# A change to a kernel

A Trainium2 kernel in raw Bass. Each change is traced through the code before it is run; then its result is given, and at the end why.

## The inputs

From the reference program:

~~~python
D_MODEL = 1024
BATCH = 1
SEQ = 256
DEPTH = 2
EPS = 1e-6
HEAD_DIM = 64
ATT_HEADS = 4
ATT_WIDTH = ATT_HEADS * HEAD_DIM
DILATED_PATTERNS = ((128, 1), (512, 4), (2048, 16))
ATT_BLOCK = 128
REL_BUCKETS = 32
REL_MAX_DISTANCE = 2048
GLA_HEADS = 4
GLA_DK = 64
GLA_DV = 128
GLA_RANK = 16
GLA_TAU = 16.0
GLA_CHUNK = 64
CONV_CH = 256
CONV_WIDTH = 3
MIX_WIDTH = ATT_WIDTH + GLA_HEADS * GLA_DV + CONV_CH
SPLIT_SIZES = (ATT_WIDTH, ATT_WIDTH, ATT_WIDTH,
               GLA_HEADS * GLA_DK, GLA_HEADS * GLA_DK,
               GLA_HEADS * GLA_DV, GLA_HEADS * GLA_DV,
               GLA_RANK,
               CONV_CH, CONV_CH, CONV_CH)
IN_COLS = 3 * ATT_WIDTH + 2 * GLA_HEADS * GLA_DK + 2 * GLA_HEADS * GLA_DV + GLA_RANK + 3 * CONV_CH
FFN_DENSE = 2816
N_EXPERTS = 8
TOP_K = 2
FFN_EXPERT = 3584
N_DENSE = (DEPTH + 1) // 2
N_MOE = DEPTH // 2
kernel_name = "hybrid_dilated_gla_shortconv_moe"
_drawn_inputs = setup_inputs
def setup_inputs(seed: int = 0) -> dict:
    key = jax.random.key(seed)
    ks = jax.random.split(key, 20)
    f32 = jnp.float32
    def nrm(k, shape, fan_in):
        return jax.random.normal(k, shape, f32) * fan_in ** -0.5
    def gain(k, shape):
        return 1.0 + 0.02 * jax.random.normal(k, shape, f32)
    return {
        "x": jax.random.normal(ks[0], (BATCH, SEQ, D_MODEL), f32),
        "w_mix_in": nrm(ks[1], (DEPTH, D_MODEL, IN_COLS), D_MODEL),
        "w_mix_out": nrm(ks[2], (DEPTH, MIX_WIDTH, D_MODEL), MIX_WIDTH),
        "g_mix": gain(ks[3], (DEPTH, D_MODEL)),
        "rel_bias": 0.2 * jax.random.normal(ks[4], (REL_BUCKETS, ATT_HEADS), f32),
        "gla_w_gate": nrm(ks[5], (DEPTH, GLA_RANK, GLA_HEADS * GLA_DK), GLA_RANK),
        "gla_b_gate": 0.1 * jax.random.normal(ks[6], (DEPTH, GLA_HEADS * GLA_DK), f32),
        "gla_g_norm": gain(ks[7], (DEPTH, GLA_DV)),
        "conv_w": nrm(ks[8], (DEPTH, CONV_WIDTH, CONV_CH), CONV_WIDTH),
        "g_ffn": gain(ks[9], (DEPTH, D_MODEL)),
        "ffn_w1": nrm(ks[10], (N_DENSE, D_MODEL, FFN_DENSE), D_MODEL),
        "ffn_w3": nrm(ks[11], (N_DENSE, D_MODEL, FFN_DENSE), D_MODEL),
        "ffn_w2": nrm(ks[12], (N_DENSE, FFN_DENSE, D_MODEL), FFN_DENSE),
        "moe_router": nrm(ks[13], (N_MOE, D_MODEL, N_EXPERTS), D_MODEL),
        "moe_w1": nrm(ks[14], (N_MOE, N_EXPERTS, D_MODEL, FFN_EXPERT), D_MODEL),
        "moe_w3": nrm(ks[15], (N_MOE, N_EXPERTS, D_MODEL, FFN_EXPERT), D_MODEL),
        "moe_w2": nrm(ks[16], (N_MOE, N_EXPERTS, FFN_EXPERT, D_MODEL), FFN_EXPERT),
        "g_final": gain(ks[17], (D_MODEL,)),
    }
def setup_inputs(seed=0):
    import zlib
    import numpy as np
    out = dict(_drawn_inputs(seed))
    spreads = {}
    factors = {}
    for name, (base, spread) in spreads.items():
        noise = np.random.default_rng([zlib.crc32(name.encode()), seed]).standard_normal(out[name].shape)
        drawn = base * np.exp(spread * noise) if base else spread * noise
        out[name] = __import__('jax').numpy.asarray(drawn.astype(out[name].dtype))
    for name, factor in factors.items():
        out[name] = (out[name] * factor).astype(out[name].dtype)
    return out
~~~

## The kernel

This version passes the check below. Parts that the changes do not touch are left out, as marked.

~~~python
from contextlib import ExitStack
import numpy as np
import concourse.bass as bass
from concourse import mybir
F32 = mybir.dt.float32
F32R = mybir.dt.float32r
I32 = mybir.dt.int32
U8 = mybir.dt.uint8
ALU = mybir.AluOpType
ACT = mybir.ActivationFunctionType
AX = mybir.AxisListType.X
ds = bass.ds
P = 128
D = 1024
SEQ = 256
NT = SEQ // P
KD = D // P
# ... lines 18 to 24 left out
EXPERTS = 8
F_DENSE = 2816
F_EXPERT = 3584
FC = 512
BLOCK = 2048
LEVELS = 7
GROUPS = 3
CAP = 32 * GROUPS
LIGHT = GROUPS - 1
# ... lines 34 to 36 left out
QUARTER = [256, 256, 256, 128]
STEPS = len(QUARTER)
# ... lines 39 to 69 left out
SLOTS = 6
RAW_FIXED = 3
K_ID, K_IOTA, K_DOWN = 0, P, 2 * P
K_SLOT = K_DOWN + 16
K_LEV = K_SLOT + GROUPS + 1
# ... lines 75 to 83 left out
def raw_plan():
    slot, use, before, count, last = {}, {}, {}, [0] * SLOTS, [None] * SLOTS
    for n in range(MOE0):
# ... lines 87 to 89 left out
        count[s] += 1
        use[n], last[s] = count[s], n
# ... lines 92 to 103 left out
def ring_plan():
    home, behind, arrival = {}, {}, {}
    held, count, quads = {}, {}, 0
# ... lines 107 to 115 left out
    while f < SWEEPS * PER_SWEEP:
        n = load_size(f)
        count[home[f]] = count.get(home[f], 0) + 1
        for b in range(n):
            arrival[f + b] = home[f], count[home[f]]
        f += n
    return home, behind, arrival
def shape_constants():
    c = np.zeros((P, K_COLS), np.float32)
    c[:, K_ID:K_ID + P] = np.eye(P)
    s, t = np.meshgrid(np.arange(P), np.arange(P), indexing="ij")
    masks = np.zeros((P, LEVELS * P), np.int32)
    for level in range(LEVELS):
        half = 1 << level
        mid = t // (2 * half) * (2 * half) + half
        between = np.where(t >= mid, (s >= mid) & (s <= t), (s > t) & (s < mid))
        c[:, K_LEV + level * P:K_LEV + (level + 1) * P] = between
        masks[:, level * P:(level + 1) * P] = (s // (2 * half) == t // (2 * half)) & (s < mid) & (t >= mid)
    c[:, K_LEV + 7 * P:K_LEV + 8 * P] = s > t
# ... lines 135 to 141 stand in the diff
    onehot = np.zeros((REL_BUCKETS + 1, 512), np.float32)
    dist = 255 - np.arange(512)
    exact = REL_BUCKETS // 2
    d = np.maximum(dist, 0)
    ratio = np.log(np.maximum(d, 1).astype(np.float32) / exact) / np.float32(np.log(REL_MAX_DISTANCE / exact))
    large = np.minimum(exact + (ratio * (REL_BUCKETS - exact)).astype(np.int32), REL_BUCKETS - 1)
    onehot[np.where(d < exact, d, large), np.arange(512)] = 1.0
    held = sum(((dist >= 0) & (dist % dil == 0) & (dist // dil <= win // dil)).astype(np.int32)
               for win, dil in DILATED_PATTERNS)
    onehot[REL_BUCKETS] = np.where(held > 0, np.log(np.maximum(held, 1)), FAR)
    return c, masks, onehot
def trunk(nc, x_in, w_mix_in, w_mix_out, g_mix, rel_bias, gla_w_gate, gla_b_gate, gla_g_norm, conv_w,
# ... lines 154 to 158 left out
    with ctx:
        at = [(nc.sbuf_base + 63) // 64 * 64]
        def place(name, cols, dt=F32, offset=None):
            size = 1 if dt == U8 else 4
            where = at[0] if offset is None else offset
            t = nc.alloc_sbuf_tensor_at(name, [P, cols], dt, offset=where)
            if offset is None:
                at[0] += (cols * size + 63) // 64 * 64
            return t
# ... lines 168 to 172 left out
        for i in range(SLOTS):
            to = w_at + 8 * BLOCK * ((i - MOE0) % SLOTS)
            whi.append(place(f"whi{i}", BLOCK, F32R, offset=to))
            wlo.append(place(f"wlo{i}", BLOCK, F32R, offset=to + 4 * BLOCK))
        at[0] = w_at + 8 * BLOCK * SLOTS
        x = place("x", NT * D)
        h_at = at[0]
        h = place("h", NT * D)
        f_at = at[0]
        f_hi = place("f_hi", KD * SEQ, F32R)
# ... lines 183 to 194 left out
        g_row = place("g_row", D)
        f_lo_at = at[0]
        f_lo = place("f_lo", KD * SEQ, F32R)
# ... lines 198 to 238 left out
        gT_at = at[0]
# ... lines 240 to 242 left out
        at[0] = ffn_arena
        at[0] += ARENA * 4 * BLOCK
        xe = [place("xe0", KD * CAP, offset=sums_at + 4 * 2 * NT * CAP), place("xe1", KD * CAP, offset=g_row_at)]
        gate_at = at[0]
        gate = [place(f"gate{i}", GROUPS * 256) for i in range(2)]
# ... lines 248 to 255 stand in the diff
        ones_r = place("ones_r", P, F32R, offset=masks_at)
        moe_end = at[0]
        ring_at = [raw_at, w_at, ffn_arena + 4 * BLOCK, w_at + 16 * BLOCK, w_at + 32 * BLOCK]
        ring = [place(f"ring{i}", 4 * BLOCK, offset=ring_at[i]) for i in range(QUADS)]
        ring.append(place("ring_end", 2 * BLOCK, offset=f_lo_at))
        assert max(mix_end, dense_end, moe_end) <= nc.sbuf_usable_end, (mix_end, dense_end, moe_end)
        xn = place("xn", NT * D, offset=f_at)
# ... lines 263 to 285 left out
        psum = ctx.enter_context(nc.psum_tensor("psum", [P, 8 * 512], F32))
        bank = [psum[:, 512 * i:512 * (i + 1)] for i in range(8)]
        bias_dram = nc.dram_tensor("bias_by_distance", [P, NH * 512], F32).ap()
        bias_once = nc.dram_tensor("bias_once", [NH, 512], F32).ap()
        fold_of = gate[1][0:2 * EXPERTS, PAIRS:PAIRS + FOLD]
        def logit_cols_of(t):
            return gate[1][0:2 * EXPERTS, 2 * P * (t + 1):2 * P * (t + 1) + P]
        def sem(name):
            return ctx.enter_context(nc.semaphore(name))
# ... lines 295 to 323 left out
        moe_used, e_silu, e_g, e_gT = (sem(n) for n in ("moe_used", "e_silu", "e_g", "e_gT"))
# ... lines 325 to 329 left out
        down_end, last_back = sem("down_end"), sem("last_back")
        last_full = [sem(f"last_full{i}") for i in range(2)]
        gains_ps, gains_sb, half_ready = sem("gains_ps"), sem("gains_sb"), sem("half_ready")
        y_sb, y_split, back_ps, added = (sem(n) for n in ("y_sb", "y_split", "back_ps", "added"))
# ... lines 334 to 338 left out
        def halves(tile_, i):
            return tile_.rearrange("p (n two h) -> p n two h", two=2, h=1 << i)
        def level_banks(n):
            o = 512 * (4, 2)[n % 2]
            return psum[:, o:o + 1024]
        def quarter(f, j, t):
            return f[:, 4 * j * SEQ:4 * (j + 1) * SEQ].rearrange("p (k s) -> p k s", k=4)[:, :, t * P:(t + 1) * P]
        def values_of(c0, c1):
            return psum[:, 5 * 512:7 * 512].rearrange("p (b c) -> p b c", b=2)[:, :, c0:c1]
# ... lines 348 to 350 left out
        def blocks_done(sweep, p, turn=0):
            return PER_EXPERT * turn + (RING + PER_SWEEP * sweep + 2 * 4 + p + 1)
        def y_count(sweep, e, turn=0):
            return turn + ((EXPERTS + 1) * sweep + e)
        def groups(sweep, p):
            return LIGHT if p in LIGHT_PLACES and sweep == 0 else GROUPS
        def banks(j, n):
            o = 3 * 512 * (j % 2)
# ... lines 359 to 371 stand in the diff
        def places_at(p):
            return 4 if p in PAIR_PLACES else 2
        def rows_at(p):
            return xe[1 - p % 2]
        def gathering(sweep, p):
            return (EXPERTS // 2 + 1) * sweep + (0 if p < 0 else (p + 3) // 2)
        def two_rows(first, n, i):
            two = psum[:, 512 * first:512 * (first + n)].rearrange("p (b c) -> p b c", b=n)[:, :, 0:4 * CAP]
            return two.rearrange("p b (k c) -> p b k c", k=2)[:, :, :, CAP * i:CAP * (i + 1)]
# ... lines 381 to 387 left out
        def _(sp):
            def fill(n, src, rows, cols, turn=0, per=0, uses=0):
# ... lines 390 to 392 left out
                until = None if before is None else sp.lower_val(per * turn + before + 1)
                load = sp.dma_start(dst, src)
                if until is not None:
# ... lines 396 to 399 left out
            def mixer(l):
                b = BASE[l]
                w = ktiles(w_mix_in[l])
                for i, (c, nc_, k, nk) in enumerate(MIX_IN):
# ... lines 404 to 408 left out
                for i, r in enumerate(OUT_ROWS):
                    fill(b + N_IN + i, ktiles(wo[r:r + 2 * P, :]), 2, D)
            def dense_chunk(c, turn):
                n = DENSE0 + 6 * c
                cols = ds(turn * FC + c * FC, FC)
                for i, w in enumerate((ffn_w1, ffn_w3)):
# ... lines 415 to 418 left out
                for k in range(2):
                    rows = ffn_w2[0][ds(turn * FC + (c * FC + 2 * P * k), 2 * P), :]
                    fill(n + 4 + k, ktiles(rows), 2, D, turn, 6)
            def front_done(f):
# ... lines 423 to 425 left out
                elif f < 4:
                    sp.wait_ge(lo_ready, MOE0 - 2 * (1 - f // 2))
                elif f < 8:
                    sp.wait_ge(block_used, MOE0 - SLOTS + f // 2 - 1)
                elif f < 12:
# ... lines 431 to 433 left out
            def load(f, src):
                n, (i, b) = load_size(f), ring_home[f]
                behind = ring_behind[f + n - 1]
                if behind is None:
                    front_done(f)
                    sp.dma_start(ring[i][:, BLOCK * b:BLOCK * (b + n)], src).then_inc(moe_full[i][b], 16)
                else:
                    sp.dma_start(ring[i][:, BLOCK * b:BLOCK * (b + n)], src
                                 ).wait_op(moe_used, RING + behind + 1, "sem-ge").then_inc(moe_full[i][b], 16)
            def load_up(f, who, j, some=None):
                some = some or range(8 if j < STEPS - 1 else 4)
                b = some.start
                while b < some.stop:
                    n, at_ = load_size(f + b), b % 4
# ... lines 448 to 458 left out
            def load_end(f, who):
                w = moe_w2[0][:, 8 * P * (STEPS - 1):].rearrange("e (p k) d -> p e k d", k=4)
                until = RING + ring_behind[f + 1] + 1
                for k, n, landed in ((0, 2, last_full[0]), (2, 1, last_full[1]), (3, 1, moe_full[QUADS][0])):
                    src = w[:, ds(who, 1), k:k + n].rearrange("p e k d -> p (e k d)")
                    sp.dma_start(ring[QUADS][:, D * k:D * (k + n)], src
                                 ).wait_op(moe_used, until, "sem-ge").then_inc(landed, 16)
# ... lines 466 to 494 left out
            for t in range(NT):
                sp.dma_start(x[:, t * D:(t + 1) * D], x_in[0, t * P:(t + 1) * P, :]).then_inc(x_loaded[t], 16)
# ... lines 497 to 510 left out
            count = sp.value_load(most_int[0:1, 0:1], min_val=0, max_val=SEQ)
# ... lines 512 to 516 left out
            sp.dma_start(out[0, 0:P, :], h[:, 0:D]).then_inc(stored, 16)
            sp.wait_ge(half_ready, 1)
            sp.dma_start(out[0, P:SEQ, 0:512], h[:, D:D + 512]).then_inc(stored, 16)
            sp.wait_ge(h_ready, 10)
            sp.dma_start(out[0, P:SEQ, 512:D], h[:, D + 512:2 * D]).then_inc(stored, 16)
            sp.wait_ge(stored, 16 * (NT + 1))
        @block.gpsimd
        def _(pool):
# ... lines 525 to 531 left out
            def bias_tiles(l):
                for i, (tile_, n) in enumerate(((bias0, P), (bias1, 2 * P))):
                    src = bass.AP(tensor=bias_dram.tensor, offset=255 - P * i, ap=[[NH * 512 - 1, P], [512, NH], [1, n]])
                    pool.dma_start(tile_[:].rearrange("p (h s) -> p h s", h=NH), src).then_inc(bias_loaded, 16)
# ... lines 536 to 580 left out
            pool.wait_ge(moe_used, blocks_done(0, PER_EXPERT * (EXPERTS - 2) + 27))
# ... lines 582 to 585 left out
            count = pool.value_load(most_int[0:1, 0:1], min_val=0, max_val=SEQ)
            with pool.If(count > CAP):
                pool.wait_ge(moe_used, blocks_done(SWEEPS - 1, PER_EXPERT * (EXPERTS - 2) + 27))
# ... lines 589 to 591 left out
        def _(act):
            def split(n, turn=0, per=0):
# ... lines 594 to 599 left out
                nc.scalar.copy(whi[w][:, 0:size], raw[s][:, 0:size]).then_inc(hi_ready, 1)
            def norm_squares(i, t):
                act.wait_ge(x_ready, 2 * (i - 1) + t + 1) if i else act.wait_ge(x_loaded[t], 16)
                to = h[:, t * D:(t + 1) * D] if i != 3 else psum[:, 512 * (0 if t else 6):512 * (2 if t else 8)]
# ... lines 604 to 606 left out
                nc.scalar.activation(ms[:, t:t + 1], sq[:, t:t + 1], ACT.Copy, scale=1.0 / D, bias=EPS).then_inc(means, 1)
            def turn_hi(i, t):
                for j in range(2):
                    act.wait_ge(hT_ps, 4 * i + 2 * t + j + 1)
                    nc.scalar.copy(quarter(f_hi, j, t), four(bank[2 * t + j])).then_inc(hT_hi, 1)
# ... lines 612 to 616 left out
            def mixer(l):
                b = BASE[l]
                act.wait_ge(gr_ps, l + 1)
                nc.scalar.copy(gr[:, 0:512], bank[4][:]).then_inc(gr_sb, 1)
# ... lines 621 to 623 left out
                nc.scalar.copy(av[:].rearrange("p (t c) -> p t c", t=NT), values_of(0, 256)).then_inc(av_sb, 1)
                split(b + 6)
                act.wait_ge(block_used, b + 4)
                nc.scalar.copy(gr[:, 512:1024], bank[7][:]).then_inc(gr_sb, 1)
# ... lines 628 to 631 left out
                nc.scalar.copy(glr[0:RANK, :], bank[2][0:RANK, 0:256]).then_inc(glr_sb, 1)
                act.wait_ge(block_used, b + 5)
                nc.scalar.copy(cin[:], bank[3][:]).then_inc(cin_sb, 1)
# ... lines 635 to 638 left out
                nc.scalar.copy(qT[:], bank[0][:]).then_inc(qk_sb, 1)
                act.wait_ge(block_used, b + 7)
                nc.scalar.copy(kT[:], bank[1][:]).then_inc(qk_sb, 1)
# ... lines 642 to 648 left out
                nc.scalar.copy(log_hi[:], log_a[:]).then_inc(log_cast, 1)
                act.wait_ge(gv_ps, l + 1)
                nc.scalar.copy(gv[:, 0:512], bank[5][:]).then_inc(gv_sb, 1)
# ... lines 652 to 660 left out
                nc.scalar.copy(gv[:, 512:1024], bank[6][:]).then_inc(gv_sb, 1)
# ... lines 662 to 675 left out
                nc.scalar.copy(gkT[:], bank[5][:]).then_inc(gqk_sb, 1)
                for j in range(3):
                    act.wait_ge(pT_ps, 3 * l + j + 1)
                    nc.scalar.copy(pT[:, 512 * j:512 * (j + 1)], bank[j][:]).then_inc(pT_sb, 1)
# ... lines 680 to 689 left out
                nc.scalar.copy(f_hi[:, 0:512], bank[0][:]).then_inc(mix_hi, 1)
                act.wait_ge(conv_sb, l + 1)
                nc.scalar.copy(f_hi[:, 512:1024], cy[:]).then_inc(mix_hi, 1)
# ... lines 693 to 713 left out
                if l:
                    act.wait_ge(logit_rows, 1)
                    nc.scalar.copy(logit_cols_of(0), bank[4][0:2 * EXPERTS, 0:P]).then_inc(logit_cols, 1)
# ... lines 717 to 726 left out
            def d_gT(c, t, turn=0, width=FC):
                act.wait_ge(gT_ps, 2 * turn + 2 * c + t + 1)
                nc.scalar.copy(gT_hi[t][:, 0:width], bank[2 * t][:, 0:width]).then_inc(gT_h, 1)
# ... lines 730 to 757 left out
            def silu(sweep, j, p, e, turn, n):
                act.wait_ge(moe_used, blocks_done(sweep, p + PER_EXPERT * e, turn))
                q = QUARTER[j]
                nc.scalar.activation(by_group(gate[j % 2][:], q, n), banks(j, n)[:, :, 0:q], ACT.Silu
                                     ).then_inc(e_silu, 1)
            def gathered(sweep, p):
                v = gathering(sweep, p)
                act.wait_ge(xe_ps, 2 * v + 1)
                if p <= 0:
                    nc.scalar.copy(rows_at(p + 1)[:, 0:4 * CAP], bank[3 if p < 0 else 0][:, 0:4 * CAP]).then_inc(xe_act, 1)
                    return
                for i in range(2):
                    to = rows_at(p + 1 + i)[:, 0:4 * CAP].rearrange("p (b k c) -> p b k c", b=2, k=2)
                    ins = nc.scalar.copy(to, two_rows(0, 2, i))
                ins.then_inc(xe_act, 1)
            def expert(sweep, e, turn=0, last=False):
                for j, p in enumerate((-1, 7, 19, 27)):
                    silu(sweep, j, p, e, turn, groups(sweep, e))
                    if last and sweep == 0 and j == 1:
                        act.wait_ge(gains_ps, 1)
                        for half in range(2):
# ... lines 779 to 795 stand in the diff
                    expert(sweep, e)
                expert(sweep, EXPERTS - 1, last=True)
            for t in range(NT):
                norm_squares(0, t)
            split(0)
# ... lines 801 to 804 left out
            nc.scalar.copy(setup_bias[0:NH, :], bank[4][0:NH, :]).then_inc(bias_sb, 1)
# ... lines 806 to 808 left out
            nc.scalar.copy(router_parts[:, :, 0, :], router_whole).then_inc(router_split, 1)
# ... lines 810 to 818 left out
            for t in range(NT):
                act.wait_ge(roots, 6 + t + 1)
                act.wait_ge(h_ready, 6 + t + 1)
                nc.scalar.activation(xn[:, t * D:(t + 1) * D], h[:, t * D:(t + 1) * D], ACT.Copy,
# ... lines 823 to 829 left out
            count = act.value_load(most_int[0:1, 0:1], min_val=0, max_val=SEQ)
            with act.If(count > CAP):
# ... lines 832 to 836 left out
        def _(dve):
# ... lines 838 to 848 left out
            def rest(dst, src, hi, sem_in, value, sem_out):
                dve.wait_ge(sem_in, value)
                nc.vector.tensor_tensor(dst, src, hi.bitcast(F32), ALU.subtract).then_inc(sem_out, 1)
            def norm_row(i, t):
                dve.wait_ge(roots, 2 * i + t + 1)
                if i == 0:
                    dve.wait_ge(g_ps, 1)
                    nc.vector.scalar_tensor_tensor(h[:, t * D:(t + 1) * D], psum[:, 6 * 512:8 * 512], rs[:, t:t + 1],
                                                   x[:, t * D:(t + 1) * D], ALU.mult, ALU.mult).then_inc(h_ready, 1)
# ... lines 858 to 862 left out
                if i == 4 and t == NT - 1:
                    for half, done in ((0, half_ready), (1, h_ready)):
                        o, c = t * D + 512 * half, 512 * half
# ... lines 866 to 877 left out
            def ties():
                square = [P, EXPERTS, EXPERTS]
                first = gate[1][:, 0:EXPERTS * EXPERTS].rearrange("p (a b) -> p a b", a=EXPERTS)
# ... lines 881 to 890 left out
            def mixer(l):
# ... lines 892 to 929 left out
                def level_operands(i):
# ... lines 931 to 933 left out
                    to, e = halves(mixed[i % 3][:], i), halves(decays[i % 2][:], i)
# ... lines 935 to 1092 left out
            def gathered(sweep, p):
# ... lines 1094 to 1100 left out
                for i in range(2):
                    to = rows_at(p + 1 + i)[:, 4 * CAP:8 * CAP].rearrange("p (b k c) -> p b k c", b=2, k=2)
                    ins = nc.vector.tensor_copy(to, two_rows(2, 2, i))
                ins.then_inc(xe_dve, 1)
            def route():
# ... lines 1106 to 1108 left out
                fresh = bank[4][:, SEQ:SEQ + NT * FOLD].rearrange("p (t c) -> p t c", t=NT)
                flat = gate[0][:, 0:NT * PAIRS].rearrange("p (t c) -> p t c", t=NT)
                versus_ = gate[0][:, 0:NT * PAIRS].rearrange("p (t a b) -> p t a b", t=NT, a=EXPERTS)
                least = gate[1][:, 0:PAIRS].rearrange("p (t c) -> p t c", t=1)
# ... lines 1113 to 1146 left out
            def order_experts():
# ... lines 1148 to 1163 left out
                for to, of, some in ((0, 0, 1), (1, 4, 1), (2, 1, 1), (3, 5, 1), (4, 2, 1), (5, 6, 1), (6, 3, 1), (7, 7, 1)):
                    nc.vector.tensor_copy(order[:, to:to + some], load[:, of:of + some])
                link(nc.vector.memset(rank[:, 0:1], 0.0))
                link(nc.vector.tensor_scalar(limit, rank, float(n - len(LIGHT_PLACES)), -32.0 * (GROUPS - LIGHT), ALU.is_ge, ALU.mult))
                link(nc.vector.tensor_scalar(limit, limit, float(CAP), None, ALU.add))
                link(nc.vector.tensor_tensor(load, counts, limit, ALU.subtract))
                link(nc.vector.tensor_reduce(most, load, AX, ALU.max))
                nc.vector.tensor_scalar(most_int[:, 0:1], most, float(CAP), None, ALU.add).then_inc(count_sb, 1)
            def mult(sweep, j, e, turn):
                dve.wait_ge(e_silu, STEPS * turn + (STEPS * (EXPERTS * sweep + e) + j + 1))
                q, rows_ = QUARTER[j], groups(sweep, e)
# ... lines 1175 to 1185 stand in the diff
                    ins = nc.vector.tensor_scalar(diag[:, P * t:P * (t + 1)], ident(),
                                                  place1[:, ds(who + EXPERTS * t, 1)], None, ALU.mult)
# ... lines 1188 to 1194 stand in the diff
            def chosen_expert(at_):
                return dve.value_load(order[0:1, ds(at_, 1)], min_val=0, max_val=EXPERTS - 1)
            def expert(sweep, e, turn=0, last=False):
                v = turn + (EXPERTS * sweep + e)
                if isinstance(turn, int):
                    dve.wait_ge(count_sb, 1)
# ... lines 1201 to 1205 left out
                elif e in PAIR_PLACES:
                    pick_rows(chosen_expert(e + 1), chosen_expert(e + 2))
                for j in range(1, STEPS):
                    mult(sweep, j, e, turn)
                if e == 0 or e in PAIR_PLACES:
# ... lines 1211 to 1231 stand in the diff
                        ins.then_inc(x_ready, 1)
                if last and sweep in (0, SWEEPS - 1):
                    return
                ins.then_inc(added, 1)
                dve.wait_ge(added, v + 2)
            def sweep_experts(sweep):
                if sweep:
                    for t in range(NT):
                        to = place1[:, EXPERTS * t:EXPERTS * (t + 1)]
                        link(nc.vector.tensor_tensor(to, to, limit, ALU.subtract) if sweep == 1 else
                             nc.vector.tensor_scalar(to, to, -float(CAP), None, ALU.add))
# ... lines 1243 to 1254 left out
            nc.vector.memset(small2[:, 56:57], 0.0).then_inc(moe_used, RING)
# ... lines 1256 to 1288 left out
            count = dve.value_load(most_int[0:1, 0:1], min_val=0, max_val=SEQ)
            with dve.If(count > CAP):
# ... lines 1291 to 1298 left out
        def _(pe):
            mm = nc.tensor.matmul
            def split3(dst, a_hi, a_lo, b_hi, b_lo, start, stop):
                mm(dst, a_hi, b_hi, start=start, stop=False)
# ... lines 1303 to 1319 left out
            def by_feature(blocks, cols, outs, free=True):
                ks = [(n, k) for n, nk in blocks for k in range(nk)]
# ... lines 1322 to 1348 left out
            def by_token(blocks, cols, t, bk, at_, signal):
                ks = [(n, k) for n, nk in blocks for k in range(nk)]
# ... lines 1351 to 1376 left out
            def first_values():
                def part(t, ks, f, w, first=False, last=False):
                    for k in ks:
                        ins = mm(bank[(5, 6)[t]][:, 0:AV_COLS], f[:, k * SEQ + t * P:k * SEQ + (t + 1) * P],
                                 w[k // 4][:, AV_COLS * (k % 4):AV_COLS * (k % 4 + 1)], start=first and k == 0,
                                 stop=last and k == KD - 1, skip_group_check=True)
                        if last and t == NT - 1 and k % 4 == 3:
                            ins.then_inc(block_used, 1)
# ... lines 1385 to 1405 left out
            def mixer(l):
# ... lines 1407 to 1433 left out
                for t in range(NT):
                    n = P * (t + 1)
                    for i in range(NH):
                        off, pr = head(i)
                        bk = ((0, 3), (1, 2))[t][i % 2]
# ... lines 1439 to 1471 left out
                def level(n):
# ... lines 1473 to 1483 left out
                    to = level_banks(n)
# ... lines 1485 to 1495 left out
                def conv_part(out_, half):
                    n = b + 11 + half
                    pe.wait_ge(lo_ready, n + 1)
                    bk, at_ = 1, SEQ * (out_ % 2)
# ... lines 1500 to 1591 left out
            def up(bk, f, blocks, width, waits, signal, between=None):
# ... lines 1593 to 1630 left out
            def dense_up(c, t, i, turn=0, between=None):
                n = DENSE0 + 6 * c + 2 * i
                if c < DENSE_FULL:
                    blocks = [((n + k) % SLOTS, 4, 6 * turn + n + k + 1) for k in range(2)]
                    width = FC
                else:
                    n = DENSE0 + 6 * c + i
                    blocks = [(n % SLOTS, 8, n + 1)]
# ... lines 1639 to 1642 left out
            def dense_down(c, t, turn=0):
                n = DENSE0 + 6 * c + 4
                if c < DENSE_FULL:
                    blocks = [((n + k) % SLOTS, 6 * turn + n + k + 1) for k in range(2)]
                else:
                    n = DENSE0 + 6 * c + 2
                    blocks = [(n % SLOTS, n + 1)]
                down(4 + 2 * t, gT_hi[t], gT_lo[t], blocks, c == 0, c == DENSE_FULL, gT_ready,
                     2 * turn + 2 * c + t + 1, y_ps if t == 0 else None)
            def dense_chunk(c, turn=0):
# ... lines 1653 to 1662 left out
                elif c < DENSE_FULL:
# ... lines 1664 to 1675 left out
            def gather(v, first):
                pe.wait_ge(pick_sb, v + 1)
                for k in range(KD):
                    for t in range(NT):
                        a = t * D + k * P
                        ins = mm(bank[first + k // 4][:, k % 4 * CAP:(k % 4 + 1) * CAP], xn[:, a:a + P],
# ... lines 1682 to 1684 left out
            def gather_two(v, done):
                pe.wait_ge(pick_sb, v + 1)
                for k in range(KD):
# ... lines 1688 to 1691 left out
                    for t in range(NT):
                        a = t * D + k * P
                        ins = mm(bank[k // 2][:, 2 * CAP * (k % 2):2 * CAP * (k % 2 + 1)], xn[:, a:a + P],
                                 pick[:, 2 * CAP * t:2 * CAP * (t + 1)], start=t == 0, stop=t == NT - 1)
                ins.then_inc(xe_ps, 1)
            def turn_places(v, bk):
                pe.wait_ge(diag_sb, v + 1)
                mm(bank[bk][:, 0:SEQ], ones_r[:], diag[:], start=True, stop=True).then_inc(rows_ps, 1)
            def arrived(f, turn):
                (i, b), n = ring_arrival[f]
                pe.wait_ge(moe_full[i][b], 16 * n)
            def e_up(j, f, turn, rows_, some, n=GROUPS):
                q = QUARTER[j]
                nk = 1 if j < STEPS - 1 else 2
                for b in some:
                    w = ring_block(f + b).rearrange("p (i k c) -> p k i c", k=nk, i=2)
                    arrived(f + b, turn)
                    for kk in range(nk):
                        k = nk * b + kk
                        for g in range(n):
                            for t in range(4):
                                o = 32 * t
                                ins = mm(banks(j, n)[o:o + 32, g, 0:2 * q].rearrange("p (i c) -> p i c", i=2),
                                         rows_[:, k * CAP + 32 * g:k * CAP + 32 * (g + 1)],
# ... lines 1716 to 1791 stand in the diff
                f = PER_SWEEP * sweep + 8 + PER_EXPERT * e
                n, rows_ = groups(sweep, e), rows_at(e)
                pe.wait_ge(added, v + 1)
                e_up(1, f, turn, rows_, range(0, 8), n)
                e_down(sweep, 0, f + 8, e, turn, n)
                if last and sweep == 0:
                    pe.wait_ge(gains_loaded, 16 * 4)
                    for half in range(2):
                        ins = mm(bank[(2, 5)[half]][:], ones[0:1, :], g_row[0:1, 512 * half:512 * (half + 1)],
                                 start=True, stop=True)
                    ins.then_inc(gains_ps, 1)
                e_up(2, f + 12, turn, rows_, range(0, 8), n)
                e_down(sweep, 1, f + 20, e, turn, n)
                e_up(3, f + 24, turn, rows_, range(0, 4), n)
                done = STEPS * (EXPERTS * sweep + e) + 3
# ... lines 1807 to 1809 left out
                elif e in PAIR_PLACES:
# ... lines 1811 to 1818 left out
                else:
                    then = groups(sweep, e + 1)
# ... lines 1821 to 1828 left out
            def sweep_experts(sweep):
# ... lines 1830 to 1833 left out
                if sweep == 0:
                    for t in range(NT):
                        ins = mm(bank[7][:, 0:8], ones[:], chosen[:, 8 * t:8 * t + 8].bitcast(F32), start=t == 0,
# ... lines 1837 to 1858 left out
            def logits(t, parts):
                for part in parts:
                    for k in range(KD):
                        if k % 4 == 0:
                            pe.wait_ge((hT_hi, hT_ready)[part], 12 + 2 * t + k // 4 + 1)
# ... lines 1864 to 1884 left out
            mm(bank[5][:, 8:16], after, chosen[:, 0:8], start=False, stop=True).then_inc(place_ps, 1)
# ... lines 1886 to 1889 left out
            count = pe.value_load(most_int[0:1, 0:1], min_val=0, max_val=SEQ)
# ... lines 1891 to 1894 left out
def kernel(x, w_mix_in, w_mix_out, g_mix, rel_bias, gla_w_gate, gla_b_gate, gla_g_norm, conv_w, g_ffn,
# ... lines 1896 to 1903 left out
    given.update(conv_w=taps, gla_g_norm=np.asarray(gla_g_norm).T)
# ... lines 1905 to 1908 left out
    end = w13[..., cut:].reshape(2, EXPERTS, KD // 8, 4, 2, P, F_EXPERT - cut)
    end = end.transpose(1, 2, 5, 3, 0, 4, 6).reshape(EXPERTS, -1, P, 4 * BLOCK)
    given.update(moe_up=np.concatenate([whole, end], axis=1))
    w_in = np.asarray(w_mix_in)
    given.update(w_mix_in=np.concatenate([w_in[..., :768], w_in[..., 2304:2304 + RANK], w_in[..., 768:2304],
                                          w_in[..., 2304 + RANK:]], axis=-1))
    given.update(g_cols=np.asarray(g_ffn)[1].reshape(KD, P).T)
    c, m, o = shape_constants()
    given.update(shape_consts=c, shape_masks=m, shape_buckets=o)
# ... lines 1918 to 1927 left out
~~~

## The check

Each version is built for the chip and then run in the instruction-level simulator with its race detector on. The run must end, and the outputs must be finite and agree with the reference within bounds. A version can fail by a data race, a semaphore race, a deadlock, NaN or inf, wrong values, a read of memory that it has not written, or a refusal by the build. The simulator fills memory that was never written with NaN and refuses most reads of bytes that still belong to an earlier tile.

## Change 1, to the kernel above

~~~diff
--- before.py
+++ after.py
@@ -135,7 +135,8 @@
     c[:, K_LEV + 8 * P:K_LEV + 9 * P] = s <= t
     c[:, K_IOTA:K_IOTA + P] = np.arange(P)
     c[:, K_DOWN:K_DOWN + 16] = np.tile(np.arange(EXPERTS, 0, -1), 2)
-    c[:, K_SLOT:K_SLOT + GROUPS] = 32 * np.arange(GROUPS) + (np.arange(P) % 32)[:, None]
+    c[:, K_SLOT] = np.arange(P) % 64
+    c[:, K_SLOT + 1] = 64 + np.arange(P) % 32
     same = (np.arange(P)[:, None] % EXPERTS == np.arange(EXPERTS)).astype(np.float32)
     c[:, K_FOLD:K_FOLD + PAIRS] = (same[:, None, :] - same[:, :, None]).reshape(P, PAIRS)
     c[:, K_FOLD + PAIRS:] = same
@@ -248,8 +249,8 @@
         gT_at = at[0]
         gT = [place(f"gT{i}", GROUPS * 256, offset=o) for i, o in enumerate((gT_at, h_at))]
         at[0] += 4 * GROUPS * 256
-        y_hi = place("y_hi", GROUPS * 256, F32R, offset=gate_at + 4 * GROUPS * 256)
-        y_lo = place("y_lo", GROUPS * 256, F32R, offset=gT_at)
+        y_hi = place("y_hi", 1024, F32R, offset=gate_at)
+        y_lo = place("y_lo", 1024, F32R, offset=gate_at + 4 * 1024)
         pickT = place("pickT", GROUPS * SEQ, F32R, offset=h_at + 4 * D)
         diag = place("diag", SEQ, F32R, offset=h_at + 4 * D + 4 * GROUPS * SEQ)
         pick = place("pick", 2 * NT * CAP, offset=sums_at)
@@ -359,13 +360,12 @@
             return psum[:, o:o + n * 512].rearrange("p (g c) -> p g c", g=n)
         def by_group(tile_, width, n):
             return tile_[:, 0:256 * n].rearrange("p (g c) -> p g c", g=n)[:, :, 0:width]
-        def rows_of(tile_, n):
-            return tile_[:, 0:256 * n].rearrange("p (g c) -> p g c", c=256) if n == LIGHT else tile_[:]
+        def wide(n):
+            return 512 * (n - 1)
         def down_rows(n):
-            two = psum[:, 6 * 512:8 * 512].rearrange("p (g c) -> p g c", g=2)[:, :, 0:256]
-            return two if n == LIGHT else psum[:, 6 * 512:6 * 512 + n * 256]
-        def down_place(g, n):
-            return (6 + g, 0) if n == LIGHT else (6 + g // 2, 256 * (g % 2))
+            return psum[:, 6 * 512:6 * 512 + wide(n)]
+        def piece(tile_, n, c):
+            return tile_[:, 0:wide(n)].rearrange("p (a c) -> p a c", a=n - 1)[:, :, 256 * c:256 * (c + 1)]
         def ring_block(f):
             i, b = ring_home[f]
             return ring[i][:, BLOCK * b:BLOCK * (b + 1)]
@@ -779,17 +779,17 @@
                             ins = nc.scalar.copy(g_row[:, 512 * half:512 * (half + 1)], bank[(2, 5)[half]][:])
                         ins.then_inc(gains_sb, 1)
                 if last:
-                    n = groups(sweep, e) - 1
+                    n = groups(sweep, e)
                     act.wait_ge(down_end, sweep + 1)
-                    nc.scalar.copy(y_hi[:, 0:256 * n], bank[6][:, 0:256 * n]).then_inc(y_sb, 1)
+                    nc.scalar.copy(piece(y_hi, n, 0), piece(psum[:, 6 * 512:], n, 0)).then_inc(y_sb, 1)
                     act.wait_ge(moe_used, blocks_done(sweep, PER_EXPERT * e + 33))
-                    nc.scalar.copy(y_hi[:, 256 * n:256 * (n + 1)], bank[7][:, 0:256]).then_inc(y_sb, 1)
+                    nc.scalar.copy(piece(y_hi, n, 1), piece(psum[:, 6 * 512:], n, 1)).then_inc(y_sb, 1)
                     return
                 if e == 0 or e in PAIR_PLACES:
                     gathered(sweep, e)
                 act.wait_ge(moe_used, blocks_done(sweep, PER_EXPERT * e + 37, turn))
                 n = groups(sweep, e)
-                nc.scalar.copy(rows_of(y_hi, n), down_rows(n)).then_inc(y_sb, 1)
+                nc.scalar.copy(y_hi[:, 0:wide(n)], down_rows(n)).then_inc(y_sb, 1)
             def sweep_experts(sweep):
                 gathered(sweep, -1)
                 for e in range(EXPERTS - 1):
@@ -1175,11 +1175,11 @@
                 hidden_ = by_group(gate[j % 2][:], q, rows_)
                 nc.vector.tensor_tensor(hidden_, hidden_, banks(j, rows_)[:, :, q:2 * q], ALU.mult).then_inc(e_g, 1)
                 dve.wait_ge(e_g, STEPS * turn + (STEPS * (EXPERTS * sweep + e) + j + 1))
-                for o, n in ((0, rows_ * q),) if j < STEPS - 1 else tuple((256 * g, q) for g in range(rows_)):
-                    a = o * q // 256
-                    k = q // 32
-                    ins = nc.vector.transpose(gT[j % 2][:, a:a + n].rearrange("p (b k s) -> p b k s", k=k, s=32),
-                                              gate[j % 2][:, o:o + n].rearrange("p (b c k) -> p b k c", c=32, k=k))
+                k = q // 32
+                to = gT[j % 2][:, 0:rows_ * q].rearrange("p (k b s) -> p b k s", b=rows_, s=32)
+                for g, n in ((0, rows_),) if q == 256 else tuple((g, 1) for g in range(rows_)):
+                    ins = nc.vector.transpose(to[:, g:g + n], gate[j % 2][:, 256 * g:256 * g + n * q].rearrange(
+                        "p (b c k) -> p b k c", c=32, k=k))
                 ins.then_inc(e_gT, 1)
             def spread_places(who):
                 for t in range(NT):
@@ -1188,7 +1188,7 @@
                 ins.then_inc(diag_sb, 1)
             def picks_turned(sweep, e, v):
                 dve.wait_ge(rows_ps, v + 1)
-                for g in range(groups(sweep, e)):
+                for g in range(groups(sweep, e) - 1):
                     ins = nc.vector.tensor_scalar(pickT[:, SEQ * g:SEQ * (g + 1)], bank[places_at(e)][:, 0:SEQ],
                                                   consts[:, K_SLOT + g:K_SLOT + g + 1], None, ALU.is_equal)
                 ins.then_inc(pickT_sb, 1)
@@ -1211,21 +1211,22 @@
                     gathered(sweep, e)
                 picks_turned(sweep, e, v)
                 if last:
-                    n = 256 * (groups(sweep, e) - 1)
-                    rest(y_lo[:, 0:n], bank[6][:, 0:n], y_hi[:, 0:n], y_sb, y_count(sweep, e) + 1, y_split)
-                    rest(y_lo[:, n:n + 256], bank[7][:, 0:256], y_hi[:, n:n + 256], y_sb, y_count(sweep, e) + 2, y_split)
+                    n = groups(sweep, e)
+                    for c in range(2):
+                        rest(piece(y_lo, n, c), piece(psum[:, 6 * 512:], n, c), piece(y_hi, n, c),
+                             y_sb, y_count(sweep, e) + c + 1, y_split)
                 else:
                     n = groups(sweep, e)
-                    rest(rows_of(y_lo, n), down_rows(n), rows_of(y_hi, n), y_sb, y_count(sweep, e, turn) + 1, y_split)
+                    rest(y_lo[:, 0:wide(n)], down_rows(n), y_hi[:, 0:wide(n)], y_sb, y_count(sweep, e, turn) + 1, y_split)
                 if not last:
                     dve.wait_ge(back_ps, turn + ((EXPERTS - 1) * sweep + e + 1))
                 for t in range(NT):
                     if last:
                         dve.wait_ge(last_back, NT * sweep + t + 1)
-                        back = psum[:, 2048 * t:2048 * (t + 1)].rearrange("p (q c) -> p q c", q=4)[:, :, 0:256]
+                        back = psum[:, 2048 * t:2048 * t + D]
                     else:
-                        back = psum[:, 3 * 512:7 * 512].rearrange("p (q c) -> p q c", q=4)[:, :, 256 * t:256 * (t + 1)]
-                    old = x[:, t * D:(t + 1) * D].rearrange("p (q c) -> p q c", q=4)
+                        back = psum[:, 3 * 512 + D * t:3 * 512 + D * (t + 1)]
+                    old = x[:, t * D:(t + 1) * D]
                     ins = nc.vector.scalar_tensor_tensor(old, back, gates[:, ds(who + EXPERTS * t, 1)], old,
                                                          ALU.mult, ALU.add)
                     if last and sweep in (0, SWEEPS - 1):
@@ -1716,76 +1717,76 @@
                                          w[:, kk, :, q * t:q * (t + 1)],
                                          start=k == 0, stop=k == KD - 1)
                     ins.then_inc(moe_used, 1)
+            def down_pair(j, n, w, c0, c1, count, start, stop):
+                a = 32 * count * n
+                for h in range(2):
+                    o = 1024 * (n % 2) + 512 * h
+                    ins = mm(bank[6][64 * h:64 * (h + 1), c0:c1], gT[j % 2][:, a:a + 64], w[:, o + c0:o + c1],
+                             start=start and n == 0, stop=stop, skip_group_check=True)
+                return ins
+            def down_third(j, n, w, c0, c1, start, stop):
+                a = 32 * GROUPS * n + 64
+                for h in range(2):
+                    o, at_ = 1024 * (n % 2) + 512 * h, 64 * h + 32 * (n % 2)
+                    ins = mm(bank[7][at_:at_ + 32, c0:c1], gT[j % 2][:, a:a + 32], w[:, o + c0:o + c1],
+                             start=start and n < 2, stop=stop, skip_group_check=True)
+                return ins
             def e_down(sweep, j, f, e, turn, count):
                 pe.wait_ge(e_gT, STEPS * turn + (STEPS * (EXPERTS * sweep + e) + j + 1))
-                q_ = QUARTER[j]
-                tiles = q_ // 32
-                for n in range(tiles):
-                    w = ring_block(f + n // 2)
-                    if n % 2 == 0:
-                        arrived(f + n // 2, turn)
-                    for g in range(count):
-                        a = q_ * g + 32 * n
-                        bk, at_ = down_place(g, count)
-                        for q in range(4):
-                            o = 1024 * (n % 2) + 256 * q
-                            ins = mm(bank[bk][32 * q:32 * (q + 1), at_:at_ + 256],
-                                     gT[j % 2][:, a:a + 32], w[:, o:o + 256], start=j == 0 and n == 0 and at_ == 0,
-                                     stop=j == STEPS - 1 and n == tiles - 1, skip_group_check=True)
-                    if n % 2:
-                        ins.then_inc(moe_used, 1)
+                for b in range(QUARTER[j] // 64):
+                    w = ring_block(f + b)
+                    arrived(f + b, turn)
+                    end = j == STEPS - 1 and b == QUARTER[j] // 64 - 1
+                    for n in (2 * b, 2 * b + 1):
+                        ins = down_pair(j, n, w, 0, 512, count, j == 0, end and n % 2 == 1)
+                    if count == GROUPS:
+                        for n in (2 * b, 2 * b + 1):
+                            ins = down_third(j, n, w, 0, 512, j == 0, end)
+                    ins.then_inc(moe_used, 1)
             def last_down(sweep, f, e):
                 j = STEPS - 1
                 pe.wait_ge(e_gT, STEPS * EXPERTS * sweep + STEPS * e + j + 1)
-                blocks = QUARTER[j] // 64
                 count = groups(sweep, e)
-                def group(b, g, ks):
-                    bk, at_ = down_place(g, count)
-                    w = ring_block(f + b)
+                def part(b, c, ks):
                     for k in ks:
-                        a = QUARTER[j] * g + 32 * (2 * b + k)
-                        for q in range(4):
-                            o = 1024 * k + 256 * q
-                            ins = mm(bank[bk][32 * q:32 * (q + 1), at_:at_ + 256],
-                                     gT[j % 2][:, a:a + 32], w[:, o:o + 256], start=False, stop=b == blocks - 1 and k == 1,
-                                     skip_group_check=True)
+                        end = b == QUARTER[j] // 64 - 1 and k == 1
+                        ins = down_pair(j, 2 * b + k, ring_block(f + b), 256 * c, 256 * (c + 1), count, False, end)
+                        if count == GROUPS:
+                            ins = down_third(j, 2 * b + k, ring_block(f + b), 256 * c, 256 * (c + 1), False, end)
                     return ins
                 pe.wait_ge(last_full[0], 16 * (sweep + 1))
-                for g in range(count):
-                    ins = group(0, g, (0, 1))
+                for c in range(2):
+                    ins = part(0, c, (0, 1))
                 ins.then_inc(moe_used, 1)
                 pe.wait_ge(last_full[1], 16 * (sweep + 1))
-                for g in range(count):
-                    group(1, g, (0,))
+                for c in range(2):
+                    part(1, c, (0,))
                 arrived(f + 1, 0)
-                for g in range(count):
-                    ins = group(1, g, (1,))
-                    if g == count - 2:
-                        ins.then_inc(down_end, 1)
-                ins.then_inc(moe_used, 1)
-            def back(t, g, first, at_, n=GROUPS):
-                for part in (y_hi, y_lo):
-                    for q in range(4):
-                        a = SEQ * g + t * P
-                        ins = mm(bank[first + q][:, at_:at_ + 256], pickT[32 * q:32 * (q + 1), a:a + P],
-                                 part[32 * q:32 * (q + 1), 256 * g:256 * (g + 1)], start=g == 0 and part is y_hi,
-                                 stop=g == n - 1 and part is y_lo)
+                part(1, 0, (1,)).then_inc(down_end, 1)
+                part(1, 1, (1,)).then_inc(moe_used, 1)
+            def back(t, first, c0, c1, n):
+                for i, part in enumerate((y_hi, y_lo)):
+                    for g in range(n - 1):
+                        for h in range(2):
+                            a = SEQ * g + t * P
+                            ins = mm(bank[first + h][:, c0:c1], pickT[64 * h:64 * (h + 1), a:a + P],
+                                     part[64 * h:64 * (h + 1), 512 * g + c0:512 * g + c1], start=i == 0 and g == 0,
+                                     stop=i == 1 and g == n - 2)
                 return ins
             def scatter(sweep, e, turn, v):
                 pe.wait_ge(y_split, y_count(sweep, e, turn) + 1)
                 pe.wait_ge(pickT_sb, v + 1)
                 n = groups(sweep, e)
                 for t in range(NT):
-                    for g in range(n):
-                        ins = back(t, g, 3, 256 * t, n)
+                    ins = back(t, 3 + 2 * t, 0, 512, n)
                 ins.then_inc(back_ps, 1)
             def last_scatter(sweep):
                 pe.wait_ge(pickT_sb, EXPERTS * (sweep + 1))
                 n = groups(sweep, EXPERTS - 1)
                 for t in range(NT):
-                    for g in range(n):
-                        pe.wait_ge(y_split, y_count(sweep, EXPERTS - 1) + down_place(g, n)[0] - 5)
-                        ins = back(t, g, 4 * t, 0, n)
+                    for c in range(2):
+                        pe.wait_ge(y_split, y_count(sweep, EXPERTS - 1) + c + 1)
+                        ins = back(t, 4 * t, 256 * c, 256 * (c + 1), n)
                     ins.then_inc(last_back, 1)
             def expert(sweep, e, turn=0, last=False):
                 v = turn + (EXPERTS * sweep + e)
~~~

### Trace

1. The diff, hunk by hunk.
 - Constants: `K_SLOT` column 0 becomes p%64 and column 1 becomes 64+p%32.
 - Placement: `y_hi` and `y_lo` grow to 1024 columns, at `gate_at` and `gate_at + 4096`.
 - Helpers: `wide`, `down_rows` and `piece` replace the group helpers, over banks 6 and 7.
 - ScalarE: the `y_hi` copies change, two column pieces for the last expert; `y_sb`, `down_end`.
 - VectorE `mult`: `gT` order becomes (k b s). `picks_turned` makes n-1 masks. `rest`, `back` and the final add are reshaped; `y_split`, `added`.
 - TensorE: `down_pair` (bank 6, 64 rows), `down_third` (bank 7, 32 rows); `last_down` splits by columns; `back` contracts 64 partitions; scatter uses banks 3-6, last scatter banks 0, 1, 4, 5.

2. Transposed layout. For q=256 and three groups, k=8, so `to` puts block k, group b at column 96k+32b. `down_pair` reads 64 columns from `a = 32 * count * n`: n=0 gives 0-63, n=7 gives 672-735. `down_third` at n=7 reads 736-767, the end of a 768-column `gT`. For q=128, k=4; three instructions read `gate` columns 256g to 256g+127 and fill 384 columns, and n=3 ends at 384. For two groups the step is 64 and the pair takes the whole block. The order agrees on both sides.

3. Down weights. The block is `ring_block(f + b)`, with o = 1024(n%2)+512h. For h=1, n odd, o=1536 and the slice ends at 2048, inside the block. Output partitions 64h to 64h+63 hold features 512h+c of slots 0-63. Both operands span 128 partitions, M is 64 or 32, and N is at most 512, one bank.

4. Do the start flags clear a live sum? In bank 6 only n=0, j=0 starts, once per h, on quadrants {0,1} and {2,3}; n=1 accumulates. In bank 7, n=0 starts quadrants 0 and 2, n=1 starts 1 and 3, and `start and n < 2` is false from n=2. The Trainium skill's PSUM page gives the cleared region as bank times written quadrants, so none of these clears another's bits.

5. Scatter values. `pickT` for g=0 compares with p%64, matching bank 6. For g=1 it compares with 64+p%32, so both halves of each 64-partition slice select the same slot, and even and odd partial sums are added by the contraction. `back` at g=1 reads columns 512-1023 of `y_hi`. Slots 64-95 are covered once; LIGHT uses only g=0. The result lands in banks 3+2t and 4+2t, matching `3 * 512 + D * t`. Values agree.

6. Counts. `e_down` increments `moe_used` once per block, as before: four for j<3, two for j=3. `last_down` still gives two. `y_sb` and `y_split` still receive two in the last expert; `down_end` and `last_back` keep their totals. No wait loses its supply.

7. Placement. The gates occupy 0-6143 relative to `gate_at`, `gT[0]` 6144-9215. `y_hi` occupies 0-4095: all of `gate[0]` and 256 columns of `gate[1]`. `y_lo` occupies 4096-8191: the rest of `gate[1]` and 512 columns of `gT[0]`. The sum of the arena is unchanged, because the tiles are overlays.
 Question: does the next expert's `silu(j=0)` write `gate[0]` while scatter still reads `y_hi`? Formerly `y_hi` was only on `gate[1]`, which is written at j=1 after `pe.wait_ge(added, v + 1)`. The j=0 wait is `moe_used` at p=-1, the preceding expert's last block. Whether scatter is issued before that block is in the omitted tail of TensorE's `expert`. This remains undecided.

8. The last expert: `down_end`, three groups. Order on TensorE: `part(0,0)`, `part(0,1)`, `part(1,0,(0,))`, `part(1,1,(0,))`, then `part(1, 0, (1,)).then_inc(down_end, 1)`, then `part(1, 1, (1,)).then_inc(moe_used, 1)`. The first increments after columns 0-255 of banks 6 and 7 are finished. The second still writes columns 256-511 of bank 6, via two `down_pair` matmuls, and of bank 7, via two `down_third` matmuls.
 ScalarE does `act.wait_ge(down_end, sweep + 1)` and then copies `piece(psum[:, 6 * 512:], n, 0)`. With n=3, a=2, so the piece is columns 0-255 of bank 6 and of bank 7, all 128 partitions. The bytes are disjoint from TensorE's, but the banks and quadrants are the same.

9. Is there a line that orders the two? The copy waits only on `down_end`; the wait on `blocks_done(sweep, PER_EXPERT * e + 33)` comes after it and guards piece 1. TensorE has no wait between the two `part` calls. The PSUM page says a TensorE write and a ScalarE read in one bank and quadrant collide even at disjoint columns, and that guarding must be by bank and quadrant, not by address. The old code had groups 0 and 1 in bank 6 and the remaining group in bank 7, so `down_end` released a bank that TensorE had finished with. The column split removes that separation. With LIGHT the same happens in bank 6 alone.

10. A second pair in the same place. After the first `y_sb`, VectorE's `rest(piece(y_lo, n, 0), ...)` reads banks 6 and 7, while ScalarE, once block 33 is done, reads piece 1 of the same banks. Nothing makes ScalarE wait for `y_split`. The same page counts reads by two engines on one bank and quadrant as a collision. Previously these were bank 6 against bank 7.

11. Last scatter. Its c=0 product waits for `y_split` +1 and c=1 for +2. Its starts at columns 256-511 clear bits of a bank whose columns 0-255 are complete, and nothing accumulates there later. Banks 0, 1 then 4, 5 are apart from 6 and 7. VectorE adds bank 0-1 while TensorE writes 4-5. No collision there.

12. Weighing. Layout, flags and counts hold. The forecast is an unordered PSUM access by two engines in banks 6 and 7 at the last expert, TensorE's write beside ScalarE's read, with the ScalarE/VectorE pair behind it. The `gate[0]` overlay could give an earlier race, also of the same kind, but its deciding lines are omitted. The remaining doubt is whether disjoint columns of a bank are reported.

Verdict before the run: it fails with a data race (chance of passing: 27 in 100).

### Result

The version failed with a data race.

~~~text
PsumBankConflict: PSUM bank conflict (core 0): Activation READ(psum) and the earlier PE WRITE(psum) both use PSUM bank 6, partitions 0-31, and nothing orders them: the earlier instruction is PE instruction #5891 and engine Activation is only synchronized with PE instructions through #5890.
Prior Instruction I-12111 :  PE Matmult out=[dt.float32@psum_set+3328:[[4096, 64], [1, 256]]] in=[dt.float32@ring_end_138_set+3328:[[4096, 128], [1, 256]], dt.float32@gT1_126_set+192:[[768, 128], [1, 64]]] start_tensor_calc=False stop_tensor_calc=True tile_size=(128, 64) tile_position=(0, 0) 
Current Instruction I-2721 : ACT TensorCopy wait:S[down_end]>=1 out=[dt.float32r@y_hi_127_set:[[1024, 128], [1, 256]]] in=[dt.float32@psum_set+3072:[[4096, 128], [1, 256]]]  update:S[y_sb]++1
~~~

## Trying a fix

Steps 8 and 9 found this fault: PE #5890 carries `down_end`, #5891 opens `part(1, 1, (1,))` at column 3328, 256 into bank 6, and the ScalarE copy starts at 3072. Step 10 names its twin, ScalarE's second copy beside `rest`. Halves by 64 partitions, already separated by h, cure both.

~~~diff
--- before.py
+++ after.py
@@ -366,5 +366,5 @@
             return psum[:, 6 * 512:6 * 512 + wide(n)]
         def piece(tile_, n, c):
-            return tile_[:, 0:wide(n)].rearrange("p (a c) -> p a c", a=n - 1)[:, :, 256 * c:256 * (c + 1)]
+            return tile_[64 * c:64 * (c + 1), 0:wide(n)]
         def ring_block(f):
             i, b = ring_home[f]
@@ -1718,14 +1718,14 @@
                                          start=k == 0, stop=k == KD - 1)
                     ins.then_inc(moe_used, 1)
-            def down_pair(j, n, w, c0, c1, count, start, stop):
+            def down_pair(j, n, w, c0, c1, count, start, stop, hs=(0, 1)):
                 a = 32 * count * n
-                for h in range(2):
+                for h in hs:
                     o = 1024 * (n % 2) + 512 * h
                     ins = mm(bank[6][64 * h:64 * (h + 1), c0:c1], gT[j % 2][:, a:a + 64], w[:, o + c0:o + c1],
                              start=start and n == 0, stop=stop, skip_group_check=True)
                 return ins
-            def down_third(j, n, w, c0, c1, start, stop):
+            def down_third(j, n, w, c0, c1, start, stop, hs=(0, 1)):
                 a = 32 * GROUPS * n + 64
-                for h in range(2):
+                for h in hs:
                     o, at_ = 1024 * (n % 2) + 512 * h, 64 * h + 32 * (n % 2)
                     ins = mm(bank[7][at_:at_ + 32, c0:c1], gT[j % 2][:, a:a + 32], w[:, o + c0:o + c1],
@@ -1750,8 +1750,8 @@
                 def part(b, c, ks):
                     for k in ks:
-                        end = b == QUARTER[j] // 64 - 1 and k == 1
-                        ins = down_pair(j, 2 * b + k, ring_block(f + b), 256 * c, 256 * (c + 1), count, False, end)
+                        end = b == QUARTER[j] // 64 - 1
+                        ins = down_pair(j, 2 * b + k, ring_block(f + b), 0, 512, count, False, end and k == 1, (c,))
                         if count == GROUPS:
-                            ins = down_third(j, 2 * b + k, ring_block(f + b), 256 * c, 256 * (c + 1), False, end)
+                            ins = down_third(j, 2 * b + k, ring_block(f + b), 0, 512, False, end, (c,))
                     return ins
                 pe.wait_ge(last_full[0], 16 * (sweep + 1))
@@ -1765,8 +1765,8 @@
                 part(1, 0, (1,)).then_inc(down_end, 1)
                 part(1, 1, (1,)).then_inc(moe_used, 1)
-            def back(t, first, c0, c1, n):
+            def back(t, first, c0, c1, n, hs=(0, 1)):
                 for i, part in enumerate((y_hi, y_lo)):
                     for g in range(n - 1):
-                        for h in range(2):
+                        for h in hs:
                             a = SEQ * g + t * P
                             ins = mm(bank[first + h][:, c0:c1], pickT[64 * h:64 * (h + 1), a:a + P],
@@ -1787,5 +1787,5 @@
                     for c in range(2):
                         pe.wait_ge(y_split, y_count(sweep, EXPERTS - 1) + c + 1)
-                        ins = back(t, 4 * t, 256 * c, 256 * (c + 1), n)
+                        ins = back(t, 4 * t, 0, 512, n, (c,))
                     ins.then_inc(last_back, 1)
             def expert(sweep, e, turn=0, last=False):
~~~

After `down_end`, TensorE writes only partitions 64-127 of banks 6 and 7 while ScalarE reads 0-63; `rest` and the second copy are likewise in different quadrants. Each scatter half needs exactly its own `y_split`, and every semaphore total stays. The third's stop flag now also covers its even blocks, as in `e_down`. The risk left is the `gate[0]` overlay of step 7, which rests on left-out lines, though earlier experts passed without a report. Chance of passing: 77 in 100.

The patched version passed the check.

The run confirms that the unordered access is gone. It was not run on a chip. The patch cures the fault: each last-expert half keeps its own quadrants and its own release, `down_end` for the first and `moe_used` for the second. What it gives up is the column split. Having ScalarE and VectorE wait for both parts would also mend it, but drop the overlap. "TensorE writes only partitions 64-127 of banks 6 and 7" is bank 6 alone for LIGHT. The third's new stop flag was not tested alone. It is used only with three groups, and the printed lines do not show whether the check ran a last expert with three groups.

## Why change 1 failed

The deciding rule is in the Trainium skill's PSUM page: two engines may not touch one bank and quadrant unordered, even at disjoint columns, while different quadrants of a bank may be used together. Before the change, group 1 of LIGHT lay in bank 7, as did the last of three groups, so bank 6 was finished at `down_end`. By that page, where the two accesses meet in time the chip raises an error and the reader mostly gets wrong data, so the fault is real on a chip too.

The trace in hindsight. The forecast was right, and steps 8 and 9 decided it. They worked the three-group case and added LIGHT in one sentence. The failing run was LIGHT: weight offset 3328 = 2048 + 1024 + 256 makes n = 3, so `gT1` offset 192 = 32·2·3 gives count 2.

Step 10's second pair, VectorE reading piece 0 beside ScalarE reading piece 1, was never reported; the patched version puts those reads in different quadrants. Step 7's `gate[0]` overlay rested on left-out lines. The patched version keeps that placement and no race was reported, though its ordering line is not printed. Step 12's doubt is settled: disjoint columns of a bank are reported.

To carry over. When a PSUM result is re-split by columns instead of by bank, check that the semaphore releasing the first part is raised after the last write to every bank and quadrant which that part covers, apart from writes that themselves wait for the read. Check also that two engines reading successive parts are in different banks or quadrants, or are ordered by a wait.
